# A change to a kernel

A Trainium2 kernel in raw Bass. Each change is traced through the code before it is run; then its result is given, and at the end why.

## The inputs

From the reference program:

~~~python
D_MODEL = 1024
BATCH = 1
SEQ = 1024
DEPTH = 1
HEAD_DIM = 64
Q_BLOCK = 128
NSA_HEADS = 8
NSA_KV = 1
NSA_GROUP = NSA_HEADS // NSA_KV
CMP_STRIDE = 16
CMP_LEN = 2 * CMP_STRIDE
CMP_HID = 256
SEL_BLOCK = 64
SEL_TOPK = 8
NSA_WINDOW = 512
SB_HEADS = 4
SWA_HEADS = 4
SWA_KV = 2
SWA_GROUP = SWA_HEADS // SWA_KV
SWA_WINDOW = 128
N_EXPERTS = 16
N_GROUPS = 4
EXPERTS_PER_GROUP = N_EXPERTS // N_GROUPS
TOP_K = 2
D_EXPERT = D_MODEL // 2
MOE_BLOCK = 512
N_BRANCH = 3
EPS = 1e-6
NEG = -1e30
BIG = 1e30
A_WIDTH = NSA_HEADS * HEAD_DIM
B_WIDTH = SB_HEADS * HEAD_DIM
C_WIDTH = SWA_HEADS * HEAD_DIM
IN_WIDTHS = (A_WIDTH, 6 * NSA_KV * HEAD_DIM, 3 * NSA_HEADS, 3 * B_WIDTH, C_WIDTH, 2 * SWA_KV * HEAD_DIM, N_BRANCH * D_MODEL)
N_IN = sum(IN_WIDTHS)
kernel_name = "hybrid_nsa_stickbreak_swa_moe"
f32 = jnp.float32
_drawn_inputs = setup_inputs
def setup_inputs(seed: int = 0) -> dict:
    key = jax.random.key(seed)
    ks = jax.random.split(key, 27)
    nrm = lambda k, shape, s: jax.random.normal(k, shape, f32) * s
    L, D, HD = DEPTH, D_MODEL, HEAD_DIM
    return {
        "x": nrm(ks[0], (BATCH, SEQ, D), 1.0),
        "c": nrm(ks[1], (BATCH, D), 1.0),
        "w_ada": nrm(ks[2], (L, D, 6 * D), 0.5 * D ** -0.5),
        "b_ada": nrm(ks[3], (L, 6 * D), 0.02),
        "g_norm_mix": 1.0 + nrm(ks[4], (L, D), 0.02),
        "g_norm_moe": 1.0 + nrm(ks[5], (L, D), 0.02),
        "w_in": nrm(ks[6], (L, D, N_IN), D ** -0.5),
        "cmp_pe_k": nrm(ks[7], (L, CMP_LEN, HD), 0.02),
        "cmp_w1_k": nrm(ks[8], (L, CMP_LEN * HD, CMP_HID), (CMP_LEN * HD) ** -0.5),
        "cmp_w2_k": nrm(ks[9], (L, CMP_HID, HD), CMP_HID ** -0.5),
        "cmp_pe_v": nrm(ks[10], (L, CMP_LEN, HD), 0.02),
        "cmp_w1_v": nrm(ks[11], (L, CMP_LEN * HD, CMP_HID), (CMP_LEN * HD) ** -0.5),
        "cmp_w2_v": nrm(ks[12], (L, CMP_HID, HD), CMP_HID ** -0.5),
        "nsa_q_gain": 1.0 + nrm(ks[13], (L, HD), 0.02),
        "nsa_k_gain": 1.0 + nrm(ks[14], (L, 3, HD), 0.02),
        "swa_q_gain": 1.0 + nrm(ks[15], (L, HD), 0.02),
        "swa_k_gain": 1.0 + nrm(ks[16], (L, HD), 0.02),
        "swa_sinks": nrm(ks[17], (L, SWA_HEADS), 1.0),
        "w_branch_a": nrm(ks[18], (L, A_WIDTH, D), A_WIDTH ** -0.5),
        "w_branch_b": nrm(ks[19], (L, B_WIDTH, D), B_WIDTH ** -0.5),
        "w_branch_c": nrm(ks[20], (L, C_WIDTH, D), C_WIDTH ** -0.5),
        "w_out": nrm(ks[21], (L, D, D), D ** -0.5),
        "w_router": nrm(ks[22], (D, N_EXPERTS), D ** -0.5),
        "router_bias": nrm(ks[23], (N_EXPERTS,), 0.01),
        "w_exp_gate": nrm(ks[24], (L, N_EXPERTS, D, D_EXPERT), D ** -0.5),
        "w_exp_up": nrm(ks[25], (L, N_EXPERTS, D, D_EXPERT), D ** -0.5),
        "w_exp_down": nrm(ks[26], (L, N_EXPERTS, D_EXPERT, D), D_EXPERT ** -0.5),
    }
def setup_inputs(seed=0):
    import zlib
    import numpy as np
    out = dict(_drawn_inputs(seed))
    spreads = {}
    factors = {'g_norm_mix': 6.001,
     'g_norm_moe': 2.734,
     'cmp_pe_k': 8.0,
     'cmp_w2_k': 2.855,
     'cmp_pe_v': 8.0,
     'nsa_q_gain': 8.0,
     'nsa_k_gain': 8.0,
     'swa_q_gain': 6.429,
     'swa_k_gain': 6.577,
     'swa_sinks': 187.451}
    for name, (base, spread) in spreads.items():
        noise = np.random.default_rng([zlib.crc32(name.encode()), seed]).standard_normal(out[name].shape)
        drawn = base * np.exp(spread * noise) if base else spread * noise
        out[name] = __import__('jax').numpy.asarray(drawn.astype(out[name].dtype))
    for name, factor in factors.items():
        out[name] = (out[name] * factor).astype(out[name].dtype)
    return out
~~~

## The kernel

This version passes the check below. Parts that the changes do not touch are left out, as marked.

~~~python
from contextlib import ExitStack
import numpy as np
import concourse.bass as bass
from concourse import mybir
ALU = mybir.AluOpType
ACT = mybir.ActivationFunctionType
AX = mybir.AxisListType
F32 = mybir.dt.float32
F32R = mybir.dt.float32r
BF16 = mybir.dt.bfloat16
I32 = mybir.dt.int32
U32 = mybir.dt.uint32
P = 128
BANK = 512
HD = 64
EPS = 1e-6
MASKED = -1e30
NSA_H, SB_H, SWA_H = 8, 4, 4
CMP_STRIDE, CMP_LEN, CMP_HID = 16, 32, 256
SEL_BLOCK, SEL_TOPK, NSA_WINDOW = 64, 8, 512
N_GROUPS = 4
ROW_POS, ROW_SEL, AUG = 64, 96, 112
GELU_C = 1.5957691216057308
FORCE, TAKEN, TAKEN_MIN = 1e30, 3e30, 2.5e30
SLOT = 4096
# ... lines 26 to 32 left out
        self.eng, self.sem, self.n = eng, sem, 0
# ... lines 34 to 38 left out
def hybrid_trunk(nc, x, c, w_ada, b_ada, g_norm_mix, g_norm_moe, w_in, cmp_pe_k, cmp_w1_k, cmp_w2_k, cmp_pe_v,
                 cmp_w1_v, cmp_w2_v, nsa_q_gain, nsa_k_gain, swa_q_gain, swa_k_gain, swa_sinks, w_branch_a,
                 w_branch_b, w_branch_c, w_out, w_router, router_bias, w_exp_gate, w_exp_up, w_exp_down, out):
    _, T, D = x.shape
    NT, NK = T // P, D // P
    NE, DE = w_exp_gate.shape[1], w_exp_gate.shape[3]
    A_W, B_W, C_W = NSA_H * HD, SB_H * HD, SWA_H * HD
    NC = T // CMP_STRIDE - 1
# ... lines 47 to 51 left out
    C_KC = C_QC + C_W
    C_MERGE = C_KC + C_W
# ... lines 54 to 56 left out
    win = w_in.rearrange("l (k p) n -> p (l k) n", p=P)
    wada = w_ada.rearrange("l (k p) n -> p (l k) n", p=P)
    ctx = ExitStack()
    with ctx:
        def sb(name, shape, dt=F32):
            return ctx.enter_context(nc.sbuf_tensor(name, shape, dt))
        def twice(name, shape):
            with nc.sbuf_tensor(name, shape, F32) as a:
                pass
            return a, sb(name + "_r", shape, F32R)
        def sem(name):
            return ctx.enter_context(nc.semaphore(name))
        arena = [twice(f"arena{i}", [P, 2 * SLOT]) for i in range(3)]
        def part_of(i, a=0, b=SLOT, r=0):
            return arena[i // 2][r][:, i % 2 * SLOT + a:i % 2 * SLOT + b]
        tmp = part_of(3)
        hT = part_of(4, 0, 2 * SLOT).rearrange("p (k t) -> p k t", k=NK)
# ... lines 74 to 76 left out
        heads, heads_r = twice("heads", [P, NT * NK * P])
        qaT = heads[:, :].rearrange("p (n h t) -> p n h t", n=NT, h=NSA_H)
        kv, kv_r = twice("kv", [P, 6 * T])
        kslcT, kwinT = kv[:, 0:T], kv[:, T:2 * T]
        v_slc = kv[:, 2 * T:2 * T + NT * HD].rearrange("p (n d) -> p n d", n=NT)
        v_win = kv[:, 2 * T + NT * HD:3 * T].rearrange("p (n d) -> p n d", n=NT)
        v_b = kv[:, 3 * T:5 * T].rearrange("p (n d) -> p n d", n=NT)
# ... lines 84 to 92 stand in the diff
        swa_bias = sb("swa_bias", [P, SWA_H, 2 * P])
        force = sb("force", [P, NT, NSEL])
# ... lines 95 to 103 left out
        stp = sb("stp", [P, 32])
        kcmpT, v_cmp = sb("kcmpT", [ROW_SEL, 64]), sb("v_cmp", [P, 2 * HD])
        half = sb("half", [P, NSA_H])
        psum = ctx.enter_context(nc.psum_tensor("psum", [P, 8, BANK], F32))
# ... lines 108 to 111 left out
        mod_a2, mod_b2 = mod[:, 2 * NK:3 * NK], mod[:, 3 * NK:4 * NK]
# ... lines 113 to 124 left out
        ada_ok, ada_read = sem("ada_ok"), sem("ada_read")
        tables = sem("tables")
        act_own, dve_own, pool_own = sem("act_own"), sem("dve_own"), sem("pool_own")
# ... lines 128 to 131 left out
        acc_full, acc_act, acc_dve = sem("acc_full"), sem("acc_act"), sem("acc_dve")
# ... lines 133 to 225 left out
        before = None
# ... lines 227 to 304 left out
        def evacuate_groups(eng, u, parity):
            for j, g in enumerate(u["groups"]):
                if g % 2 != parity:
                    continue
                bank, blocks = group(u, j)
# ... lines 310 to 314 left out
                elif u["kind"] == "out":
                    src, dst = bank, heads[:, (u["n"] * 2 + j) * BANK:(u["n"] * 2 + j + 1) * BANK]
                else:
                    if u["v"] >= 2:
                        eng.wait_ge(pv_done, u["v"] - 1)
                    src, dst = bank[:, 0:w], probT[u["v"] % 2][:, 4 * j * P:4 * j * P + w]
                if parity == 0:
                    ins = nc.scalar.activation(dst, src, ACT.Copy)
# ... lines 323 to 359 stand in the diff
        def branch_lo(m):
            a = m % 2 * NK * P
            return part_of(0, a, a + NK * P, r=1).rearrange("p (k n) -> p k n", k=NK)
        def branch_hi(m):
            a = (2 + m % 2) * NK * P
            return part_of(0, a, a + NK * P, r=1).rearrange("p (k n) -> p k n", k=NK)
# ... lines 366 to 372 left out
        x1 = [heads[:, i * D:(i + 1) * D] for i in range(2)]
        gated = kv[:, 2 * BANK:3 * BANK]
        xr = [heads[:, (2 + i) * D:(3 + i) * D] for i in range(2)]
        xn2, h2T = heads[:, 4 * D:5 * D], heads[:, 5 * D:6 * D].rearrange("p (k t) -> p k t", k=NK)
        wout_raw = [part_of(1), kv[:, 2 * D:6 * D]]
        wout_lo = [part_of(1, r=1), kv_r[:, 2 * D:6 * D]]
        wout_hi = [part_of(4 + i, r=1) for i in range(2)]
        y_hi, y_lo = ([part_of(3, (2 * a + i) * D, (2 * a + i + 1) * D, r=1).rearrange("p (k t) -> p k t", k=NK) for i in range(2)]
                      for a in range(2))
        wout_in = w_in_slot[0:2]
# ... lines 383 to 388 stand in the diff
        mix_full, sig_ok, mix_done, y_ok = (sem(s) for s in ("mix_full", "sig_ok", "mix_done", "y_ok"))
        xr_in = [sem("xr_in0"), sem("xr_in1")]
        out_full, x1_ok, x1_sq, x1_rstd, xn2_ok, xn2_out, xn2T_full, h2T_act, h2T_dve, rt_full = (sem(s) for s in (
            "out_full", "x1_ok", "x1_sq", "x1_rstd", "xn2_ok", "xn2_out", "xn2T_full", "h2T_act", "h2T_dve", "rt_full"))
        wr_in = sem("wr_in")
        mod_rows, mod_rows_act, x1_out = sem("mod_rows"), sem("mod_rows_act"), [sem("x1_out0"), sem("x1_out1")]
        a2_bc, b2_bc = kv[:, 0:D], kv[:, D:2 * D]
        route = [kv[:, i * P:(i + 1) * P] for i in range(12)]
# ... lines 397 to 410 left out
        score_ok, chosen_ok, rank_full, dest_ok, routing_tables = (sem(s) for s in (
# ... lines 412 to 439 left out
        def _(sp):
# ... lines 441 to 456 left out
                sp.dma_start(xt[n], x2d[n * P:(n + 1) * P, :]).then_inc(x_in[n], 16)
            for i in ORDER[5:]:
# ... lines 459 to 481 stand in the diff
            def load_branch(m):
                for w, k0, k1 in ((w_branch_a, 0, 4), (w_branch_b, 4, 6), (w_branch_c, 6, 8)):
                    sp.dma_start(branch_w(m)[:, k0:k1, :], w.rearrange("l (k p) n -> p (l k) n", p=P)[:, :, m * P:(m + 1) * P]
                                 ).then_inc(branch_in[m % 2], 16)
            def load_wout(h):
                sp.dma_start(wout_raw[h].rearrange("p (k n) -> p k n", k=NK),
                             w_out.rearrange("l (k p) n -> p (l k) n", p=P)[:, :, h * BANK:(h + 1) * BANK]).then_inc(wout_in[h], 16)
            for i in range(2):
# ... lines 490 to 496 stand in the diff
            sp.wait_ge(pv_done, n_v)
            load_z(0)
# ... lines 499 to 510 left out
            for n in range(2):
                sp.dma_start(xr[n], x2d[n * P:(n + 1) * P, :]).then_inc(xr_in[n], 16)
            load_expert(0, 0)
            load_expert(0, 2)
            for n in range(1, NT + 1):
                if 2 <= n < NT:
                    sp.wait_ge(xn2_ok, n - 1)
                    sp.dma_start(xr[n % 2], x2d[n * P:(n + 1) * P, :]).then_inc(xr_in[n % 2], 16)
# ... lines 519 to 525 stand in the diff
            sp.wait_ge(dest_ok, 1)
            for e in range(2, NE):
                b_next = sp.value_load(plan_i[0:1, NE + e - 1:NE + e], min_val=1, max_val=N_BLK - 1)
# ... lines 529 to 533 left out
        def _(pool):
# ... lines 535 to 541 left out
            pool.memset(half[:, :], -0.5).then_inc(tables, 1)
            for i, g in enumerate((nsa_q_gain, nsa_k_gain[:, 0, :], nsa_k_gain[:, 1, :], nsa_k_gain[:, 2, :],
                                   swa_q_gain, swa_k_gain)):
                for lo in ((0,) if i < 4 else (0, HD)):
                    pool.dma_start(gain[lo:lo + HD, i:i + 1], g.rearrange("o d -> d o")).then_inc(gain_in, 16)
            for a, g in enumerate((cmp_w2_k, cmp_w2_v)):
                pool.dma_start(w2[:, a, :, :], g.rearrange("o (c p) d -> p (o c) d", p=P)).then_inc(gain_in, 16)
            pool.dma_start(ga_bc[:, :], b_ada[0, 2 * D:3 * D].partition_broadcast(P)).then_inc(gain_in, 16)
            pool.dma_start(gm_bias, b_ada[0, 5 * D:6 * D].partition_broadcast(P)).then_inc(gain_in, 16)
            def row_scale(n):
# ... lines 552 to 554 left out
                pool.tensor_tensor(m, m, half[:, 0:1], ALU.pow).then_inc(x_rstd, 1)
# ... lines 556 to 558 left out
            pool.memset(heads[ROW_POS:ROW_SEL, :], 0.0).then_inc(tables, 1)
# ... lines 560 to 613 left out
            pool.tensor_tensor(stp[0:HD, 16:17], stp[0:HD, 8:9], half[0:HD, 0:1], ALU.pow).then_inc(kcmp_rstd, 1)
            pool.dma_start(sink[:, :], swa_sinks[0, :].partition_broadcast(P)).then_inc(sink_in, 16)
            pool.wait_ge(mod2_ok, 1)
            for m, r in enumerate(rides):
# ... lines 618 to 621 left out
                pool.tensor_scalar(zl[:, 0:w], zs[:, 0:w], 40.0, 0.0, ALU.subtract, ALU.max).then_inc(sb_sp, 1)
# ... lines 623 to 637 left out
            pool.affine_select(out=before_b[:, :], in_=before_b[:, :], compare_op=ALU.is_gt, fill=0.0, base=0,
                               pattern=[[1, P]], channel_multiplier=-1).then_inc(routing_tables, 1)
# ... lines 640 to 646 stand in the diff
            pool.wait_ge(spare_out, 32)
            def gather(col, n):
# ... lines 649 to 659 left out
            def expert_weights_rest(e):
                pool.wait_ge(w_hi_ok, 6 * e + 6)
                pool.tensor_tensor(ew_lo(e, 2)[:, SLOT // 2:SLOT], w_raw(e, 2)[:, SLOT // 2:SLOT], ew_hi[2][:, SLOT // 2:SLOT].bitcast(F32),
                                   ALU.subtract).then_inc(w_lo_pool, 1)
# ... lines 664 to 686 left out
        def _(act):
# ... lines 688 to 751 left out
            for s in range(4 * NT, 4 * NT + 8, 2):
# ... lines 753 to 756 left out
                act.wait_ge(acc_full, s + 1)
# ... lines 758 to 765 left out
            def out_hi(n):
                if n == 0:
                    act.wait_ge(g_full, N_GATE)
# ... lines 769 to 790 stand in the diff
                    act.wait_ge(mix_full, 6 * (m - 1))
                act.activation(branch_hi(m), branch_w(m), ACT.Copy).then_inc(bw_hi_ok, 1)
            for q, s in enumerate(slots):
                u = s["unit"]
                if u:
                    k, w = u["kind"], width(u)
# ... lines 797 to 824 left out
                if r:
                    act.wait_ge(s_full, r["s"] + 1)
# ... lines 827 to 845 stand in the diff
                    branch_weights_hi(q - SPLIT0 - (NT - 1))
            out_hi(NT - 1)
            for m in range(NK):
                act.wait_ge(z_in[m % 2], 16 * (m // 2 + 1))
                for h in range(2):
                    half = z_group(m)[:, h * 3 * BANK:(h + 1) * 3 * BANK]
                    act.activation(half, half, ACT.Sigmoid).then_inc(sig_ok, 1)
                if 1 <= m and m + 1 < NK:
                    branch_weights_hi(m + 1)
            def wout_chunk(w, c):
# ... lines 856 to 862 stand in the diff
            act.activation(wout_chunk(wout_hi, 0), wout_chunk(wout_raw, 0), ACT.Copy).then_inc(wout_hi_ok, 1)
# ... lines 864 to 867 left out
            for c in range(1, 4):
                act.activation(wout_chunk(wout_hi, c), wout_chunk(wout_raw, c), ACT.Copy).then_inc(wout_hi_ok, 1)
            mixed_hi(1)
            act.wait_ge(mod_rows, 1)
            act.activation(a2_bc.rearrange("p (a d) -> p a d", a=2), psum[:, 4:6, :], ACT.Copy).then_inc(mod_rows_act, 1)
            for n in range(NT + 1):
                if n < NT:
                    act.wait_ge(x1_ok, n + 1)
                    if n:
                        act.wait_ge(x1_rstd, n)
                    act.activation(xr[n % 2], x1[n % 2], ACT.Square, accum_out=st[:, SSX:SSX + 1]).then_inc(x1_sq, 1)
                    if n + 2 < NT:
                        mixed_hi(n + 2)
                if n:
# ... lines 882 to 889 stand in the diff
                    if b_e is not None:
                        act.wait_ge(read, b_e + 1)
                    for c in range(2):
                        cs = slice(c * SLOT // 2, (c + 1) * SLOT // 2)
                        act.activation(ew_hi[i][:, cs], w_raw(e, i)[:, cs], ACT.Copy).then_inc(w_hi_ok, 1)
            def expert_tokens_hi():
                for h in range(2):
                    act.activation(xs_hi[:, 4 * h:4 * h + 4, :], psum[:, 2 + h, :].rearrange("p (k t) -> p k t", k=4),
                                   ACT.Copy).then_inc(xs_hi_ok, 1)
            for i in range(2):
                act.wait_ge(x1_out[i], 8 * NT)
            act.wait_ge(xn2_out, 16 * NT)
            act.wait_ge(y_lo_ok, NT)
            expert_weights_hi(0, None)
            act.wait_ge(xsT_full, 2)
            expert_tokens_hi()
            act.wait_ge(dest_ok, 1)
            b_next = 0
            for e in range(NE):
                b_e, b_next = b_next, act.value_load(plan_i[0:1, NE + e + 1:NE + e + 2], min_val=1, max_val=N_BLK - 1)
                if e:
                    expert_weights_hi(e, b_e)
                with act.Fori(b_e, b_next) as j:
# ... lines 913 to 915 left out
                    act.activation(aT_hi[:, 0:2, :], psum[:, 4, 0:2 * P].rearrange("p (k t) -> p k t", k=2),
                                   ACT.Copy).then_inc(aT_hi_ok, 1)
                    act.wait_ge(aT_full, j * 2 + 2)
                    act.activation(aT_hi[:, 2:4, :], psum[:, 7, 0:2 * P].rearrange("p (k t) -> p k t", k=2),
                                   ACT.Copy).then_inc(aT_hi_ok, 1)
# ... lines 921 to 923 left out
        def _(dve):
# ... lines 925 to 948 left out
            def ada_result(u):
# ... lines 950 to 952 left out
                elif u >= 4:
                    hs = slice(u % 2 * BANK, (u % 2 + 1) * BANK)
# ... lines 955 to 1128 left out
                                          ALU.mult))
                    dve.tensor_copy(o_tok[:, A_W:A_W + B_W], psum[:, 7, C_W:]).then_inc(o_read, 1)
# ... lines 1131 to 1148 stand in the diff
            for q, s in enumerate(slots):
                n, i, u = s["n"], s["i"], s["unit"]
# ... lines 1151 to 1163 left out
                if "cmp" in s:
# ... lines 1165 to 1170 left out
                    dve.tensor_tensor(cmp_s.rearrange("p (h c) -> p h c", h=NSA_H), sc,
                                      cmp_m[:, :].unsqueeze(2).to_broadcast([P, NSA_H, NC + 1]),
                                      ALU.subtract).then_inc(cmp_in, 1)
# ... lines 1174 to 1207 left out
                if r:
# ... lines 1209 to 1212 left out
                    dve.tensor_tensor(zs[:, 0:w], zs[:, 0:w], cum[:, 0:w], ALU.subtract).then_inc(sb_arg, 1)
                r, w, m = ride(q, 0)
# ... lines 1215 to 1227 stand in the diff
                    branch_weights_lo(q - SPLIT0 - NT)
            out_lo(NT - 1)
            sums = 0
            for r in range(3 * 2 * NK):
                m, b, hf = r // 6, r // 2 % 3, r % 2
                y = yT[:, m, hf * BANK:(hf + 1) * BANK]
                sig = z_group(m)[:, r % 6 * BANK:(r % 6 + 1) * BANK]
# ... lines 1235 to 1247 left out
            def wout_rest(c):
                h, cs = c // 2, slice(c % 2 * SLOT // 2, (c % 2 + 1) * SLOT // 2)
                dve.wait_ge(wout_hi_ok, c + 1)
                dve.tensor_tensor(wout_lo[h][:, cs], wout_raw[h][:, cs], wout_hi[h][:, cs].bitcast(F32),
                                  ALU.subtract).then_inc(wout_lo_ok, 1)
# ... lines 1253 to 1261 stand in the diff
                wout_rest(c)
# ... lines 1263 to 1293 stand in the diff
            dve.wait_ge(score_ok, 1)
            own(dve.tensor_tensor(val, score, rbias[:, :].unsqueeze(1).to_broadcast([P, NT, NE]), ALU.add))
            v4 = val.rearrange("p n (g e) -> p (n g) e", g=N_GROUPS)
            NG8 = NT * N_GROUPS
            g_ = [route[6 + i // 4][:, (i % 4) * NG8:(i % 4 + 1) * NG8] for i in range(8)]
# ... lines 1299 to 1425 left out
        def _(pe):
# ... lines 1427 to 1549 left out
            def scores(u):
# ... lines 1551 to 1574 left out
                for c0 in range(0, w, BANK):
# ... lines 1576 to 1581 left out
                    mm = pe.matmul(b[:, c0:c1], lhs, keys[:, k0 + c0:k0 + c1], start=True, stop=not masks)
                    for j, (m, c) in enumerate(masks):
                        mm = pe.matmul(b[:, c:c + P], identb[:, :], m[:, :], start=False, stop=(j == len(masks) - 1))
                mm.then_inc(s_full, 1)
            def transposes(u):
# ... lines 1587 to 1601 left out
                for j, g in enumerate(u["groups"]):
                    bank, blocks = group(u, j)
# ... lines 1604 to 1611 left out
            def values(u):
# ... lines 1613 to 1624 left out
                if k == "cmp":
                    for g in range(NSA_H // 2):
                        mm = pe.matmul(psum[:, 6, g * P:(g + 1) * P], pt[:, g * P:(g + 1) * P], v_cmp[:, :],
                                       start=True, stop=True)
                    mm.then_inc(pv_done, 1)
                    return
                bank, c = {"win": (7, h), "slc": (6, h), "swa": (7, h), "sb": (7, SWA_H + h)}[k]
                for j in range(u["nb"]):
                    t = u["lo"] + j
                    if k in ("win", "slc"):
                        v = (v_win if k == "win" else v_slc)[:, t, :]
                    elif k == "swa":
                        v = v_c[:, t, (h // 2) * HD:(h // 2 + 1) * HD]
                    else:
                        v = v_b[:, t, h * HD:(h + 1) * HD]
                    mm = pe.matmul(psum[:, bank, c * HD:(c + 1) * HD], pt[:, j * P:(j + 1) * P], v,
# ... lines 1641 to 1674 stand in the diff
                    if u is not s["ride"]:
                        scores(u)
# ... lines 1677 to 1692 left out
            pe.wait_ge(z_ok, N_GATE)
            for r in range(3 * 2 * NK):
                m, b, hf = r // 6, r // 2 % 3, r % 2
# ... lines 1696 to 1703 left out
                bank, ns = psum[:, 2 * (r % 4) + 1, :], slice(hf * 4, (hf + 1) * 4)
                for k in range(k0, k1):
                    pe.matmul(bank, branch_hi(m)[:, k, :], o_hi[:, ns, k, :], start=(k == k0), stop=False)
                    pe.matmul(bank, branch_hi(m)[:, k, :], o_lo[:, ns, k, :], start=False, stop=False)
                if r % 6 == 0:
                    pe.wait_ge(bw_lo_ok, m + 1)
                for k in range(k0, k1):
# ... lines 1711 to 1718 stand in the diff
            for i, m in enumerate((mod_a2, mod_b2)):
                for k in range(NK):
                    mm = pe.matmul(psum[:, 4 + 2 * i + k // 4, (k % 4) * P:(k % 4 + 1) * P], m[:, k:k + 1].to_broadcast([P, P]),
                                   ident[:, :], start=True, stop=True)
            mm.then_inc(mod_rows, 1)
            pe.wait_ge(wr_in, 32)
            for n in range(NT + 2):
                if n < NT:
                    if n >= 2:
# ... lines 1728 to 1756 stand in the diff
            pe.wait_ge(h2T_dve, NT)
            router(NT - 1)
# ... lines 1759 to 1762 left out
            for a in range(2 * NT):
                if a % NT == 0:
                    pe.wait_ge(hot_ok, a // NT + 1)
                mm = pe.matmul(psum[:, 6, 0:N_BLK], hot_p[:, a, :], hot_t[:, a, :], start=(a == 0), stop=(a == 2 * NT - 1))
            mm.then_inc(slot_full, 1)
            pe.wait_ge(hot_w_ok, 1)
            for a in range(2 * NT):
                mm = pe.matmul(psum[:, 4, 0:N_BLK], hot_p[:, a, :], hot_b[:, a, :], start=(a == 0), stop=(a == 2 * NT - 1))
            mm.then_inc(slot_w_full, 1)
# ... lines 1772 to 1776 left out
            def project_tokens(i, e, w_hi, w_lo, full):
# ... lines 1778 to 1783 left out
                for k in range(NK):
                    if k % 4 == 0:
                        pe.wait_ge(w_lo_ok, c1 + k // 4 + 1)
                    mm = pe.matmul(out, xs_hi[:, k, :], w_lo[:, k, :], start=False, stop=(k == NK - 1))
                mm.then_inc(full, 1)
# ... lines 1789 to 1796 left out
            for e in range(NE):
                b_e, b_next = b_next, pe.value_load(plan_i[0:1, NE + e + 1:NE + e + 2], min_val=1, max_val=N_BLK - 1)
                hi, lo = [as_k(ew_hi[i], i) for i in range(3)], [as_k(ew_lo(e, i), i) for i in range(3)]
                with pe.Fori(b_e, b_next) as j:
# ... lines 1801 to 1814 left out
                    for k in range(4):
# ... lines 1816 to 1821 left out
                        for h in range(2):
                            hs = slice(h * BANK, (h + 1) * BANK)
# ... lines 1824 to 1826 left out
                    for k in range(4):
                        for h in range(2):
                            mm = pe.matmul(psum[:, 5 + h, :], aT_lo[:, k, :], hi[2][:, k, h * BANK:(h + 1) * BANK],
                                           start=False, stop=(k == 3))
                    mm.then_inc(y_full, 1)
# ... lines 1832 to 1838 stand in the diff
        arrays[f"in_{name}_dram"] = a
        args.append(nc.dram_tensor(f"in_{name}_dram", a.shape, mybir.dt.from_np(a.dtype), kind="ExternalInput").ap())
    b, t, d = inputs["x"].shape
    args.append(nc.dram_tensor("out_0_dram", (b, t + P, d), F32, kind="ExternalOutput").ap())
    hybrid_trunk(nc, *args)
    return np.ascontiguousarray(run_bass_kernel_spmd(nc, [arrays], core_ids=[0]).results[0]["out_0_dram"][:, :t])
~~~

## The check

Each version is built for the chip and then run in the instruction-level simulator with its race detector on. The run must end, and the outputs must be finite and agree with the reference within bounds. A version can fail by a data race, a semaphore race, a deadlock, NaN or inf, wrong values, a read of memory that it has not written, or a refusal by the build. The simulator fills memory that was never written with NaN and refuses most reads of bytes that still belong to an earlier tile. The race detector takes semaphore waits and drains, with what follows from them, as order. Queue order serves between TensorE's matmuls and transposes, except in the row-tile case below; on another engine it does not order a compute instruction's write after an earlier compute instruction's read, whatever the distance. It also counts as data races, when nothing orders them, two engines on one PSUM bank and 32-partition quadrant, reads included; two matmuls from different row tiles of one tiling mode into one bank and quadrant; and two Pool instructions in which different Q7 cores both read or both write the same 16 partitions, the cores being counted from each operand's start partition. A wait on an engine's compute instruction covers its earlier compute instructions. Most reads of SBUF or PSUM bytes last written under another tensor's name are refused, padding included.

## Change 1, to the kernel above

~~~diff
--- before.py
+++ after.py
@@ -84,9 +84,7 @@
         v_c = kv[:, 5 * T:6 * T].rearrange("p (n d) -> p n d", n=NT)
         bc, bc_r = twice("bc", [P, 8 * T])
         qbT, kbT, qcT, kcT = (bc[:, 2 * T * i:2 * T * (i + 1)].rearrange("p (g t) -> p g t", g=2) for i in range(4))
-        gab, gab_r = twice("gab", [P, SLOT])
-        ga_bc, gm_bc = gab[:, 0:D], gab[:, D:2 * D]
-        hT_r = part_of(4, 0, 2 * SLOT, r=1).rearrange("p (k t) -> p k t", k=NK)
+        ga_bc, gm_bc = sb("ga_bc", [P, D]), sb("gm_bc", [P, D])
         ident, identb, ones_f = sb("ident", [P, P]), sb("identb", [P, P], BF16), sb("ones_f", [P, P])
         tri_causal, tri_low, tri_strict = (sb(f"tri_{s}", [P, P], BF16) for s in ("causal", "low", "strict"))
         stair = sb("stair", [P, 120], BF16)
@@ -323,37 +321,17 @@
                 else:
                     ins = nc.vector.tensor_copy(dst, src)
                 ins.then_inc(t_free[parity], 1)
-        N_GATE, FILL0, SPLIT_SLOTS = 3 * 2 * NK, 2, 2
-        SPLIT0 = FILL0 + 3 * N_GATE + SPLIT_SLOTS + 1
+        N_GATE, FILL0 = 3 * 2 * NK, 2
+        SPLIT0 = FILL0 + 3 * N_GATE + 1
         GATE_BANK = psum[:, 3, :]
-        def gate_piece(i, r):
-            u, kh = divmod(i, 2)
-            a = u % 2 * NK * P + kh * NK // 2 * P
-            return part_of(0, a, a + NK // 2 * P, r=r).rearrange("p (k n) -> p k n", k=NK // 2)
-        gate_w = [part_of(0, i * NK * P, (i + 1) * NK * P).rearrange("p (k n) -> p k n", k=NK) for i in range(2)]
-        gate_hi = [part_of(0, (4 + i) * NK // 2 * P, (5 + i) * NK // 2 * P, r=1).rearrange("p (k n) -> p k n", k=NK // 2) for i in range(2)]
+        gate_w = [part_of(0, i * NK * P, (i + 1) * NK * P).rearrange("p (k n) -> p k n", k=NK) for i in range(3)]
         z_stage = [part_of(0, 3 * NK * P + i * BANK, 3 * NK * P + (i + 1) * BANK) for i in range(2)]
-        hT_half = [hT[:, :, i * BANK:(i + 1) * BANK] for i in range(2)]
-        hT_lo = [hT_r[:, :, i * BANK:(i + 1) * BANK] for i in range(2)]
-        hT_hi = [gab_r[:, :].rearrange("p (k t) -> p k t", k=NK), hT_lo[0]]
-        gate_in, branch_in = [sem(f"gate_in{i}") for i in range(2)], [sem(f"branch_in{i}") for i in range(2)]
-        g_full, z_ok, gate_first = sem("g_full"), sem("z_ok"), sem("gate_first")
-        gw_hi_ok, gw_lo_ok, h_hi_ok, h_lo_ok = (sem(s) for s in ("gw_hi_ok", "gw_lo_ok", "h_hi_ok", "h_lo_ok"))
-        gab_out, gab_in = sem("gab_out"), sem("gab_in")
-        gab_dram = nc.dram_tensor("gab_dram", [P, 2 * D], F32, kind="Internal").ap()
+        gate_in, branch_in = [sem(f"gate_in{i}") for i in range(3)], [sem(f"branch_in{i}") for i in range(2)]
+        g_full, z_ok = sem("g_full"), sem("z_ok")
         z_out, z_in = [sem("z_out0"), sem("z_out1")], [sem("z_in0"), sem("z_in1")]
-        def gate_of(g):
-            hf, t = divmod(g, N_GATE // 2)
-            m, b = divmod(t, 3)
-            return hf, m, b
         def gate_steps(q):
-            d, mid = q - FILL0, 3 * N_GATE // 2
-            if mid <= d < mid + SPLIT_SLOTS:
-                return 0, None
-            if d >= mid:
-                d -= SPLIT_SLOTS
-            g, c = divmod(d, 3)
-            return (g, c) if 0 <= g < N_GATE else (0, None)
+            g, c = divmod(q - FILL0, 3)
+            return (g, ((0, 1, 2), (3, 4, 5), (6, 7))[c]) if 0 <= g < N_GATE else (g, ())
         def branch_w(m):
             a = m % 2 * NK * P
             return part_of(0, a, a + NK * P).rearrange("p (k n) -> p k n", k=NK)
@@ -383,6 +361,9 @@
         wout_n = [w_count[slot_n[i][-1]] + 16 for i in range(2)]
         wout_hi_ok, wout_lo_ok, y_hi_ok, y_lo_ok = (sem(s) for s in ("wout_hi_ok", "wout_lo_ok", "y_hi_ok", "y_lo_ok"))
         wr, rbias = sb("wr", [P, NK, NE]), sb("rbias", [P, NE])
+        wr_a2, rt_bias = sb("wr_a2", [P, NK, NE]), sb("rt_bias", [P, NE])
+        wr_a2_ok, rt_bias_full, rt_read = sem("wr_a2_ok"), sem("rt_bias_full"), sem("rt_read")
+        logits = heads[:, 6 * D:6 * D + P]
         N_BLK = 2 * T // P + NE
         xn_dram = nc.dram_tensor("xn_dram", [T + P, D], F32, kind="Internal").ap()
         z_dram = nc.dram_tensor("z_dram", [NK, P, 6 * BANK], F32, kind="Internal").ap()
@@ -459,23 +440,20 @@
                 if i == L_ADA2 + 1:
                     sp.wait_ge(xT_full, 4)
                 load(i)
-            sp.wait_ge(ada_read, 5)
-            sp.dma_start(gab_dram, gab[:, 0:2 * D]).then_inc(gab_out, 16)
-            def load_gate(g):
-                hf, m, b = gate_of(g)
-                sp.dma_start(gate_w[g % 2], win[:, :, C_MERGE + b * D + m * P:C_MERGE + b * D + (m + 1) * P]
-                             ).then_inc(gate_in[g % 2], 16)
+            def load_gate(t):
+                m, b = divmod(t, 3)
+                sp.dma_start(gate_w[t % 3], win[:, :, C_MERGE + b * D + m * P:C_MERGE + b * D + (m + 1) * P]
+                             ).then_inc(gate_in[t % 3], 16)
             sp.wait_ge(cmp_pe, HID_FULL)
-            for g in range(2):
-                load_gate(g)
+            for t in range(3):
+                load_gate(t)
             sp.dma_start(wr[:, :, :], w_router.rearrange("(k p) e -> p k e", p=P)).then_inc(wr_in, 16)
             sp.dma_start(rbias[:, :], router_bias.partition_broadcast(P)).then_inc(wr_in, 16)
             for g in range(N_GATE):
-                hf, m, b = gate_of(g)
                 sp.wait_ge(z_ok, g + 1)
-                sp.dma_start(z_dram[m, :, (2 * b + hf) * BANK:(2 * b + hf + 1) * BANK], z_stage[g % 2]).then_inc(z_out[g % 2], 16)
-                if g + 2 < N_GATE:
-                    load_gate(g + 2)
+                sp.dma_start(z_dram[g // 6, :, g % 6 * BANK:(g % 6 + 1) * BANK], z_stage[g % 2]).then_inc(z_out[g % 2], 16)
+                if g % 2 and g // 2 + 3 < N_GATE // 2:
+                    load_gate(g // 2 + 3)
                 if g == 0:
                     sp.dma_start(xn_dram[T:T + P, :], x2d[0:P, :]).then_inc(spare_out, 16)
                     sp.dma_start(out2d[T:T + P, :], x2d[0:P, :]).then_inc(spare_out, 16)
@@ -490,7 +468,6 @@
                 sp.wait_ge(z_out[i], 8 * N_GATE)
             load_branch(0)
             load_branch(1)
-            sp.dma_start(gab[:, 0:2 * D], gab_dram).then_inc(gab_in, 16)
             def load_z(m):
                 sp.dma_start(z_group(m), z_dram[m]).then_inc(z_in[m % 2], 16)
             sp.wait_ge(t_full, n_g)
@@ -519,7 +496,7 @@
                 sp.wait_ge(xn2_ok, n)
                 sp.dma_start(xn_dram[(n - 1) * P:n * P, :], xn2).then_inc(xn2_out, 16)
                 sp.dma_start(out2d[(n - 1) * P:n * P, :], x1[(n - 1) % 2]).then_inc(x1_out[(n - 1) % 2], 16)
-            sp.wait_ge(out_full, NT)
+            sp.wait_ge(out_full, 2 * NT)
             load_expert(0, 1)
             for i in range(3):
                 load_expert(1, i)
@@ -640,7 +617,7 @@
             for n in range(NT):
                 pool.wait_ge(x1_sq, n + 1)
                 one(pool.tensor_scalar(stp[:, 0:1], st[:, SSX:SSX + 1], 1.0 / D, EPS, ALU.mult, ALU.add))
-                pool.tensor_tensor(stp[:, 1:2], stp[:, 0:1], half[:, 0:1], ALU.pow).then_inc(x1_rstd, 1)
+                pool.tensor_tensor(stp[:, 1 + n:2 + n], stp[:, 0:1], half[:, 0:1], ALU.pow).then_inc(x1_rstd, 1)
             pool.wait_ge(xn2_out, 16 * NT)
             for i in range(2):
                 pool.wait_ge(x1_out[i], 8 * NT)
@@ -769,22 +746,6 @@
                 for g in out_of[n]["groups"]:
                     wait_evacuated(act, g)
                 act.activation(o_hi[:, n, :, :], o_raw[:, n, :, :], ACT.Copy).then_inc(o_hi_ok, 1)
-            def tokens_hi(hf):
-                act.wait_ge(gab_out, 16)
-                for kh in range(2):
-                    ks = slice(4 * kh, 4 * kh + 4)
-                    if hf == 0:
-                        act.wait_ge(acc_full, 4 * NT + 8)
-                    else:
-                        act.wait_ge(g_full, N_GATE // 2)
-                    act.activation(hT_hi[hf][:, ks, :], hT_half[hf][:, ks, :], ACT.Copy).then_inc(h_hi_ok, 1)
-            def gate_weights_hi(i):
-                u, kh = divmod(i, 2)
-                act.wait_ge(gate_in[u % 2], 16 * (u // 2 + 1))
-                act.activation(gate_hi[kh], gate_piece(i, 0), ACT.Copy).then_inc(gw_hi_ok, 1)
-            tokens_hi(0)
-            gate_weights_hi(0)
-            gate_weights_hi(1)
             def branch_weights_hi(m):
                 act.wait_ge(branch_in[m % 2], 16 * 3 * (m // 2 + 1))
                 if m >= 2:
@@ -827,19 +788,12 @@
                     if m:
                         act.wait_ge(pb_ok, m)
                     act.activation(zs[:, 0:w], score_buf(r)[:, 0:w], ACT.Copy).then_inc(sb_z, 1)
-                g, c = gate_steps(q)
-                if c == 0 and g + 1 < N_GATE:
-                    act.wait_ge(gate_first, g + 1)
-                    gate_weights_hi(2 * g + 2)
-                if c == 2:
+                g, ks = gate_steps(q)
+                if NK - 1 in ks:
                     act.wait_ge(g_full, g + 1)
                     if g >= 2:
                         act.wait_ge(z_out[g % 2], 16 * (g // 2))
                     act.activation(z_stage[g % 2], GATE_BANK, ACT.Copy).then_inc(z_ok, 1)
-                    if g + 1 == N_GATE // 2:
-                        tokens_hi(1)
-                    if g + 1 < N_GATE:
-                        gate_weights_hi(2 * g + 3)
                 if 0 <= q - SPLIT0 < NT - 1:
                     out_hi(q - SPLIT0)
                 elif 0 <= q - SPLIT0 - (NT - 1) < 2:
@@ -856,7 +810,7 @@
                 return w[c // 2][:, c % 2 * SLOT // 2:(c % 2 + 1) * SLOT // 2]
             def mixed_hi(n):
                 if n >= 2:
-                    act.wait_ge(out_full, n - 1)
+                    act.wait_ge(out_full, 2 * n - 2)
                 act.activation(y_hi[n % 2], yT[:, :, n * P:(n + 1) * P], ACT.Copy).then_inc(y_hi_ok, 1)
             act.wait_ge(mix_full, 3 * 2 * NK)
             act.wait_ge(wout_in[0], wout_n[0])
@@ -882,8 +836,8 @@
                     act.wait_ge(xn2T_full, n)
                     act.activation(h2T[:, 4:8, :], psum[:, 5, :].rearrange("p (k t) -> p k t", k=4),
                                    ACT.Copy).then_inc(h2T_act, 1)
-            act.wait_ge(rt_full, NT)
-            act.activation(route[0], psum[:, 6, 0:P], ACT.Sigmoid).then_inc(score_ok, 1)
+            act.wait_ge(rt_read, NT)
+            act.activation(route[0], logits, ACT.Sigmoid).then_inc(score_ok, 1)
             def expert_weights_hi(e, b_e):
                 for i, read in enumerate((gate_full, up_full, y_full)):
                     act.wait_ge(expert_w[3 * (e % 2) + i], e // 2 * 16 + 16)
@@ -1131,18 +1085,6 @@
             def out_lo(n):
                 dve.wait_ge(o_hi_ok, n + 1)
                 dve.tensor_tensor(o_lo[:, n, :, :], o_raw[:, n, :, :], o_hi[:, n, :, :].bitcast(F32), ALU.subtract).then_inc(o_lo_ok, 1)
-            def tokens_lo(hf):
-                for kh in range(2):
-                    ks = slice(4 * kh, 4 * kh + 4)
-                    dve.wait_ge(h_hi_ok, 2 * hf + kh + 1)
-                    dve.tensor_tensor(hT_lo[hf][:, ks, :], hT_half[hf][:, ks, :], hT_hi[hf][:, ks, :].bitcast(F32),
-                                      ALU.subtract).then_inc(h_lo_ok, 1)
-            def gate_weights_lo(i):
-                dve.wait_ge(gw_hi_ok, i + 1)
-                dve.tensor_tensor(gate_piece(i, 1), gate_piece(i, 0), gate_hi[i % 2].bitcast(F32), ALU.subtract).then_inc(gw_lo_ok, 1)
-            tokens_lo(0)
-            gate_weights_lo(0)
-            gate_weights_lo(1)
             def branch_weights_lo(m):
                 dve.wait_ge(bw_hi_ok, m + 1)
                 dve.tensor_tensor(branch_lo(m), branch_w(m), branch_hi(m).bitcast(F32), ALU.subtract).then_inc(bw_lo_ok, 1)
@@ -1215,13 +1157,6 @@
                 if r:
                     dve.wait_ge(sb_z, m + 1)
                     dve.tensor_scalar(zc[:, 0:w], zs[:, 0:w], 40.0, None, ALU.min).then_inc(sb_zc, 1)
-                g, c = gate_steps(q)
-                if c == 0 and g:
-                    gate_weights_lo(2 * g + 1)
-                if c == 1 and g + 1 < N_GATE:
-                    gate_weights_lo(2 * g + 2)
-                if c == 2 and g + 1 == N_GATE // 2:
-                    tokens_lo(1)
                 if 1 <= q - SPLIT0 < NT:
                     out_lo(q - SPLIT0 - 1)
                 elif 0 <= q - SPLIT0 - NT < 2:
@@ -1253,9 +1188,8 @@
             def mixed_lo(n):
                 dve.wait_ge(y_hi_ok, n + 1)
                 if n >= 2:
-                    dve.wait_ge(out_full, n - 1)
+                    dve.wait_ge(out_full, 2 * n - 2)
                 dve.tensor_tensor(y_lo[n % 2], yT[:, :, n * P:(n + 1) * P], y_hi[n % 2].bitcast(F32), ALU.subtract).then_inc(y_lo_ok, 1)
-            dve.wait_ge(gab_in, 16)
             dve.wait_ge(y_ok, 4 * NK)
             mixed_lo(0)
             for c in range(4):
@@ -1263,31 +1197,43 @@
             mixed_lo(1)
             dve.wait_ge(mod_rows, 1)
             own(dve.tensor_copy(b2_bc.rearrange("p (a d) -> p a d", a=2), psum[:, 6:8, :]))
+            dve.wait_ge(wr_in, 32)
+            dve.tensor_tensor(wr_a2[:, :, :], wr[:, :, :], mod_a2.unsqueeze(2).to_broadcast([P, NK, NE]), ALU.mult).then_inc(wr_a2_ok, 1)
+            def router_logits(n):
+                dve.wait_ge(rt_full, n + 1)
+                dve.scalar_tensor_tensor(logits[:, n * NE:(n + 1) * NE], psum[:, 6 + n % 2, n * NE:(n + 1) * NE], stp[:, 1 + n:2 + n],
+                                         rt_bias[:, :], ALU.mult, ALU.add).then_inc(rt_read, 1)
             for n in range(NT + 1):
                 if n < NT:
-                    dve.wait_ge(out_full, n + 1)
                     dve.wait_ge(xr_in[n % 2], 16 * (n // 2 + 1))
-                    if n:
-                        dve.wait_ge(xn2_ok, n)
                     if n >= 2:
                         dve.wait_ge(x1_out[n % 2], 16 * (n // 2))
-                    t2 = x1[n % 2].rearrange("p (a d) -> p a d", a=2)
-                    own(dve.tensor_tensor(t2, psum[:, 2 * (n % 2):2 * (n % 2) + 2, :],
-                                          ga_bc[:, :].rearrange("p (a d) -> p a d", a=2), ALU.mult))
-                    dve.tensor_tensor(x1[n % 2], x1[n % 2], xr[n % 2], ALU.add).then_inc(x1_ok, 1)
+                    for h in range(2):
+                        hs = slice(h * BANK, (h + 1) * BANK)
+                        dve.wait_ge(out_full, 2 * n + h + 1)
+                        own(dve.tensor_tensor(x1[n % 2][:, hs], psum[:, 2 * (n % 2) + h, :], ga_bc[:, hs], ALU.mult))
+                        ins = dve.tensor_tensor(x1[n % 2][:, hs], x1[n % 2][:, hs], xr[n % 2][:, hs], ALU.add)
+                    ins.then_inc(x1_ok, 1)
                     if n + 2 < NT:
                         mixed_lo(n + 2)
                 if n:
+                    m = n - 1
                     dve.wait_ge(xn2T_full, n)
                     dve.tensor_copy(h2T[:, 0:4, :], psum[:, 4, :].rearrange("p (k t) -> p k t", k=4)).then_inc(h2T_dve, 1)
-                if n < NT:
-                    dve.wait_ge(x1_rstd, n + 1)
-                    if n:
-                        dve.wait_ge(xn2_out, 16 * n)
+                    dve.wait_ge(x1_rstd, n)
+                    dve.wait_ge(x1_ok, n)
+                    if m:
+                        dve.wait_ge(xn2_out, 16 * m)
                     else:
                         dve.wait_ge(mod_rows_act, 1)
-                    own(dve.scalar_tensor_tensor(xn2, x1[n % 2], stp[:, 1:2], a2_bc, ALU.mult, ALU.mult))
+                    own(dve.scalar_tensor_tensor(xn2, x1[m % 2], stp[:, 1 + m:2 + m], a2_bc, ALU.mult, ALU.mult))
                     dve.tensor_tensor(xn2, xn2, b2_bc, ALU.add).then_inc(xn2_ok, 1)
+                if n == 2:
+                    dve.wait_ge(rt_bias_full, 1)
+                    own(dve.tensor_copy(rt_bias[:, :], psum[:, 7, BANK - NE:BANK]))
+                if n >= 2:
+                    router_logits(n - 2)
+            router_logits(NT - 1)
             score, val, t_a, oh1, oh2, t_b = r3[0], r3[1], r3[2], r3[3], r3[4], r3[5]
             dve.wait_ge(routing_tables, 1)
             dve.wait_ge(wr_in, 32)
@@ -1641,34 +1587,18 @@
                                    start=(j == 0), stop=(j == u["nb"] - 1))
                 mm.then_inc(pv_done, 1)
             def gate_matmuls(q):
-                g, c = gate_steps(q)
-                if c is None:
-                    return
-                hf = gate_of(g)[0]
-                hi, lo = hT_hi[hf], hT_lo[hf]
-                if c == 0:
-                    pe.wait_ge(h_lo_ok, 2 * hf + 2)
-                    pe.wait_ge(gw_hi_ok, 2 * g + 1)
-                    if g:
-                        pe.wait_ge(z_ok, g)
-                    for k in range(4):
-                        pe.matmul(GATE_BANK, gate_hi[0][:, k, :], hi[:, k, :], start=(k == 0), stop=False)
-                        mm = pe.matmul(GATE_BANK, gate_hi[0][:, k, :], lo[:, k, :], start=False, stop=False)
-                    mm.then_inc(gate_first, 1)
-                elif c == 1:
-                    pe.wait_ge(gw_lo_ok, 2 * g + 1)
-                    for k in range(4):
-                        pe.matmul(GATE_BANK, gate_piece(2 * g, 1)[:, k, :], hi[:, k, :], start=False, stop=False)
-                    pe.wait_ge(gw_hi_ok, 2 * g + 2)
-                    for k in range(4):
-                        pe.matmul(GATE_BANK, gate_hi[1][:, k, :], hi[:, 4 + k, :], start=False, stop=False)
-                else:
-                    for k in range(4):
-                        pe.matmul(GATE_BANK, gate_hi[1][:, k, :], lo[:, 4 + k, :], start=False, stop=False)
-                    pe.wait_ge(gw_lo_ok, 2 * g + 2)
-                    for k in range(4):
-                        mm = pe.matmul(GATE_BANK, gate_piece(2 * g + 1, 1)[:, k, :], hi[:, 4 + k, :], start=False, stop=(k == 3))
-                    mm.then_inc(g_full, 1)
+                g, ks = gate_steps(q)
+                t, hf = divmod(g, 2)
+                for k in ks:
+                    if k == 0:
+                        if hf == 0:
+                            pe.wait_ge(gate_in[t % 3], 16 * (t // 3 + 1))
+                        if g:
+                            pe.wait_ge(z_ok, g)
+                    mm = pe.matmul(GATE_BANK, gate_w[t % 3][:, k, :], hT[:, k, hf * BANK:(hf + 1) * BANK],
+                                   start=(k == 0), stop=(k == NK - 1))
+                    if k == NK - 1:
+                        mm.then_inc(g_full, 1)
             waiting = None
             for q, s in enumerate(slots):
                 for u in s["S"]:
@@ -1711,8 +1641,10 @@
                     mm = pe.matmul(bank, branch_lo(m)[:, k, :], o_hi[:, ns, k, :], start=False, stop=(k == k1 - 1))
                 mm.then_inc(mix_full, 1)
             def router(n):
+                if n >= 2:
+                    pe.wait_ge(rt_read, n - 1)
                 for k in range(NK):
-                    mm = pe.matmul(psum[:, 6, n * NE:(n + 1) * NE], h2T[:, k, :], wr[:, k, :],
+                    mm = pe.matmul(psum[:, 6 + n % 2, n * NE:(n + 1) * NE], h2T[:, k, :], wr_a2[:, k, :],
                                    start=(k == 0), stop=(k == NK - 1))
                 mm.then_inc(rt_full, 1)
             pe.wait_ge(y_ok, 4 * NK)
@@ -1728,29 +1660,45 @@
                         pe.wait_ge(x1_ok, n - 1)
                     pe.wait_ge(y_hi_ok, n + 1)
                     pe.wait_ge(y_lo_ok, n + 1)
-                    for h in range(2):
+                    bank = [psum[:, 2 * (n % 2) + h, :] for h in range(2)]
+                    def out_high(h):
                         w = wout_hi[h].rearrange("p (k n) -> p k n", k=NK)
                         for k in range(NK):
                             if n == 0 and k % 4 == 0:
                                 pe.wait_ge(wout_hi_ok, 2 * h + k // 4 + 1)
-                            pe.matmul(psum[:, 2 * (n % 2) + h, :], y_hi[n % 2][:, k, :], w[:, k, :], start=(k == 0), stop=False)
-                            pe.matmul(psum[:, 2 * (n % 2) + h, :], y_lo[n % 2][:, k, :], w[:, k, :], start=False, stop=False)
-                    for h in range(2):
+                            pe.matmul(bank[h], y_hi[n % 2][:, k, :], w[:, k, :], start=(k == 0), stop=False)
+                            pe.matmul(bank[h], y_lo[n % 2][:, k, :], w[:, k, :], start=False, stop=False)
+                    def out_low(h):
                         w = wout_lo[h].rearrange("p (k n) -> p k n", k=NK)
                         for k in range(NK):
                             if n == 0 and k % 4 == 0:
                                 pe.wait_ge(wout_lo_ok, 2 * h + k // 4 + 1)
-                            mm = pe.matmul(psum[:, 2 * (n % 2) + h, :], y_hi[n % 2][:, k, :], w[:, k, :], start=False,
-                                           stop=(k == NK - 1))
-                    mm.then_inc(out_full, 1)
+                            mm = pe.matmul(bank[h], y_hi[n % 2][:, k, :], w[:, k, :], start=False, stop=(k == NK - 1))
+                        mm.then_inc(out_full, 1)
+                    out_high(0)
+                    if n:
+                        out_low(0)
+                        out_high(1)
+                    else:
+                        out_high(1)
+                        out_low(0)
+                    out_low(1)
                 if 1 <= n <= NT:
-                    if n >= 2:
+                    if n == 1:
+                        pe.wait_ge(x1_ok, 1)
+                        for k in range(NK):
+                            mm = pe.matmul(psum[:, 7, BANK - NE:BANK], mod_b2[:, k:k + 1].to_broadcast([P, P]), wr[:, k, :],
+                                           start=(k == 0), stop=(k == NK - 1))
+                        mm.then_inc(rt_bias_full, 1)
+                        pe.wait_ge(wr_a2_ok, 1)
+                        pe.wait_ge(mod_rows_act, 1)
+                    else:
                         pe.wait_ge(h2T_act, n - 1)
                         pe.wait_ge(h2T_dve, n - 1)
                         router(n - 2)
-                    pe.wait_ge(xn2_ok, n)
+                    pe.wait_ge(x1_ok, n)
                     for k in range(NK):
-                        ins = pe.transpose(psum[:, 4 + k // 4, (k % 4) * P:(k % 4 + 1) * P], xn2[:, k * P:(k + 1) * P],
+                        ins = pe.transpose(psum[:, 4 + k // 4, (k % 4) * P:(k % 4 + 1) * P], x1[(n - 1) % 2][:, k * P:(k + 1) * P],
                                            ident[:, :])
                     ins.then_inc(xn2T_full, 1)
             pe.wait_ge(h2T_act, NT)
@@ -1832,7 +1780,7 @@
 def kernel(**inputs):
     import concourse.bacc as bacc
     from concourse.bass_utils import run_bass_kernel_spmd
-    nc = bacc.Bacc("TRN2", target_bir_lowering=False, num_devices=1, dynamic_dma_scratch_size=8192)
+    nc = bacc.Bacc("TRN2", target_bir_lowering=False, num_devices=1)
     arrays, args = {}, []
     for name in NAMES:
         a = np.ascontiguousarray(inputs[name])
~~~

### Trace

1. Hunks in order.
- Tiles: `gab` and `gab_r` go, `ga_bc` and `gm_bc` become two [P, D] tensors, and `hT_r` goes.
- Gates: the hi/lo buffers, their semaphores and `gab_dram` go; `gate_w` has three slots, `gate_in` has three semaphores, and `SPLIT0` drops by 2.
- New: `wr_a2`, `rt_bias`, `wr_a2_ok`, `rt_bias_full`, `rt_read`, `logits` in `heads`.
- SP: three-slot gate loads, z store addressing, no `gab` spill, final wait `out_full` at 2*NT.
- Pool: x1 rstd goes to column 1+n of `stp`.
- ACT: gate splits go, `mixed_hi` waits 2n-2, the sigmoid reads `logits` after `rt_read`.
- DVE: gate splits go, x1 is made in halves, xn2 moves one trip later, and `wr_a2`, the `rt_bias` copy and `router_logits` are new.
- PE: plain fp32 gate matmuls, a router in banks 6 and 7, two `out_full` counts per block, a bias matmul in bank 7, transposes of x1.
- Build call: the explicit 8192 scratch argument goes.

2. Does the space fit? `gab` with its alias took 4096*4 = 16384 B; the two new tensors take 8192 B. The larger default scratch, 16 KiB by the Trainium skill's SBUF page, adds 8192 B. `wr_a2` is 8*16*4 = 512 B and `rt_bias` is 64 B, so the net growth is about 576 B. The printed large tensors give arena 98304, heads 32768, kv 24576, bc 32768 and gains 8192, which is 196608 of about 212,800. The small tensors are partly left out, so the total cannot be formed; the growth is small.

3. Gate slots. Weight t=0 feeds g=0 and 1, and t=3 reuses slot 0. SP loads t=3 at g=1, after `z_ok` reaches 2. ACT gives that only after `g_full` 2, the last matmul of t=0. For g=3, t=4 goes to slot 1 after `z_ok` 4. For g=41, `g // 2 + 3` = 23 loads the last weight, and g=43 gives 24, which is not below 24. PE waits `gate_in[t % 3]` at 16*(t//3+1): t=3 waits 32, and t=23 waits 128 on slot 2. The counts agree.

4. Gate bank and stages. At c=0 PE waits `z_ok` g before it rewrites bank 3. ACT waits `z_out[g % 2]` at 16*(g//2): for g=2 that is 16, stage 0 stored once. Three 1024-column weights end at 3072, where `z_stage` begins, so they do not overlap. z goes to group g//6, column g%6, with t=3m+b and hf=g%2, hence 2b+hf, the same position as before. FILL0 + 3*48 = 146 ends before SPLIT0 = 147. Both operands are F32 names, hT and gate_w, so no alias name is read.

5. Output projection. Block n has counts 2n+1 and 2n+2. For n=0 PE runs high 0, high 1, low 0, low 1; for n=1 it runs high 0, low 0, high 1, low 1. Each `out_low` increments once. DVE waits 2n+h+1 and reads bank 2*(n%2)+h, while PE is on the other half's bank. `mixed_hi(2)` waits 2, both halves of block 0; `mixed_hi(7)` waits 12, block 5. PE at n=2 waits `x1_ok` 1 before it returns to banks 0 and 1. SP waits 16 at the end, and 8 blocks give 16.

6. Is x1 safe under its new readers? PE transposes x1[(n-1)%2] after `x1_ok` n. DVE rewrites slot 0 at trip 2; trip 1 waited `xn2T_full` 1, and its xn2 read was followed by `own`. The store is covered by `x1_out[0]` 16. ACT's Square reads x1[0], and `x1_rstd` 1, which DVE awaited at trip 1, depends on it. The removed `xn2_ok` wait is thereby replaced.

7. Router algebra. h2 = x1*rstd*a2 + b2, so the logits are rstd*(x1 @ (a2*wr)) + b2 @ wr. `wr_a2` multiplies per (p, k), and the broadcast `mod_b2` lhsT gives b2 @ wr on every partition. `scalar_tensor_tensor` has one PSUM tensor input and a [P, 1] SBUF scalar, which is allowed. `stp` columns 1 to 8 hold the eight rstd values, each already awaited by DVE. The mathematics holds.

8. Transpose banks 4 and 5. At n=1 PE waits `mod_rows_act` 1, so ACT has read the a2 rows. At n=2 it waits `h2T_act` 1 and `h2T_dve` 1. Writing h2T at DVE trip n follows `xn2T_full` n, which follows router(n-2) on PE's queue. This closes.

9. Bank 7 at first use. DVE's `b2_bc` copy reads banks 6 and 7; the bias matmul waits `x1_ok` 1, which is later on DVE than that copy. Its output goes to `psum[:, 7, BANK - NE:BANK]`, and DVE waits `rt_bias_full` 1 before it reads.

10. Who protects that DVE read from the next PE write to bank 7? router(1) runs at PE trip n=3 into `psum[:, 6 + n % 2, n * NE:(n + 1) * NE]`, bank 7, columns 16 to 31. Its own wait is under `if n >= 2`, so router(1) has none. Before it, PE trip 3 waits `x1_ok` 2, `y_hi_ok` 4, `y_lo_ok` 4, `h2T_act` 2 and `h2T_dve` 2.

11. Place these on DVE. Trip 2 runs in this order: x1 block 2 with `x1_ok` 3, mixed_lo(4), wait `xn2T_full` 2, h2T copy with `h2T_dve` 2, wait `x1_rstd` 2, wait `xn2_out` 16, two xn2 instructions with `xn2_ok` 2, and only then `own(dve.tensor_copy(rt_bias[:, :], psum[:, 7, BANK - NE:BANK]))`. `y_lo_ok` 4 came from mixed_lo(3) in trip 1. So every DVE count that PE awaits precedes the copy.

12. Does ACT bring the order indirectly? `h2T_act` 2 comes in ACT trip 2, after `x1_ok` 3, `x1_rstd` 2, mixed_hi(4) with `out_full` 6, and `xn2T_full` 2. None depends on the copy or on `rt_read`. Pool's `x1_rstd` 2 depends on `x1_sq` 2 only. No path leads from the copy to router(1).

13. The columns, 496 to 511 against 16 to 31, do not overlap, so the values survive a start flag that clears bits only. The PSUM page of the Trainium skill, however, makes bank and quadrant the unit of conflict: a TensorE write and a VectorE read of one bank need a semaphore even at disjoint columns. Both accesses cover all 128 partitions. Also, DVE first waits for a DMA store and two full-width xn2 instructions, while PE may go straight to router(1) once `h2T_dve` is 2.

14. Later routers. router(2) at PE trip 4 waits `rt_read` 1, after DVE has read bank 6; router(3) waits `rt_read` 2 before bank 7. DVE's router_logits(0) at trip 2 reads bank 6 while PE writes bank 7. No deadlock shows: `rt_read` 1 needs `rt_full` 1 from PE trip 2. ACT's sigmoid waits 8, and eight `rt_read` increments occur.

15. Forecast. The gate path, the output path and the algebra come through clean. The unordered pair is the DVE `rt_bias` copy from bank 7 and the router(1) matmuls into bank 7, with no wait between them on any schedule. The expected first failure is a reported PSUM bank race. A refusal for space is a smaller possibility.

Verdict before the run: it fails with a data race (chance of passing: 7 in 100).

### Result

The version failed with a data race.

~~~text
PsumBankConflict: PSUM bank conflict (core 0): DVE READ(psum) and the earlier PE WRITE(psum) both use PSUM bank 7, partitions 0-31, and nothing orders them: the earlier instruction is PE instruction #3761 and engine DVE is only synchronized with PE instructions through #3711.
Prior Instruction I-13949 :  PE Matmult out=[dt.float32@psum_set+3600:[[4096, 128], [1, 16]]] in=[dt.float32@wr_a2_set+16:[[128, 128], [1, 16]], dt.float32@heads_set+5248:[[8192, 128], [1, 128]]] start_tensor_calc=False stop_tensor_calc=False tile_size=(128, 128) tile_position=(0, 0) 
Current Instruction I-7377 : DVE TensorCopy wait:S[rt_bias_full]>=1 out=[dt.float32@rt_bias_set:[[16, 128], [1, 16]]] in=[dt.float32@psum_set+4080:[[4096, 128], [1, 16]]]  update:S[dve_own]++1
~~~

## Trying a fix

Steps 9 to 13 found it: the DVE copy to `rt_bias` (I-7377, offset 4080) and the PE matmul of router(1) (I-13949, #3761, offset 3600) share bank 7, DVE being synchronized only through #3711. The copy can be made to precede a DVE count that PE awaits before router(1); trip 1, ahead of `h2T_dve`, supplies that.

~~~diff
--- before.py
+++ after.py
@@ -1219,4 +1219,7 @@
                 if n:
                     m = n - 1
+                    if n == 1:
+                        dve.wait_ge(rt_bias_full, 1)
+                        own(dve.tensor_copy(rt_bias[:, :], psum[:, 7, BANK - NE:BANK]))
                     dve.wait_ge(xn2T_full, n)
                     dve.tensor_copy(h2T[:, 0:4, :], psum[:, 4, :].rearrange("p (k t) -> p k t", k=4)).then_inc(h2T_dve, 1)
@@ -1229,7 +1232,4 @@
                     own(dve.scalar_tensor_tensor(xn2, x1[m % 2], stp[:, 1 + m:2 + m], a2_bc, ALU.mult, ALU.mult))
                     dve.tensor_tensor(xn2, xn2, b2_bc, ALU.add).then_inc(xn2_ok, 1)
-                if n == 2:
-                    dve.wait_ge(rt_bias_full, 1)
-                    own(dve.tensor_copy(rt_bias[:, :], psum[:, 7, BANK - NE:BANK]))
                 if n >= 2:
                     router_logits(n - 2)
~~~

`h2T_dve` 1 now follows the copy on DVE, and PE awaits `h2T_dve` 1 in trip 2 and 2 in trip 3, both before router(1). No deadlock arises: the bias matmul needs only `x1_ok` 1 from DVE trip 0, beyond waits already met. Later bank 7 writes wait on `rt_read`. No semaphore or space is added. The remaining risk is a hidden fault after this point, such as a left-out user of the bytes under `logits`. Chance of passing: 87 in 100.

The patched version failed with a data race.

~~~text
RaceCondition: Single-core race (core 0)
WRITE(heads_r) without proper synchronization with prior op READ(heads) which is Activation instruction #749, but this WRITE is only synchronized with Activation instructions through #748.
Prior Instruction I-3877 : ACT Activation wait:S[rt_read]>=8 out=[dt.float32@kv_set:[[6144, 128], [1, 128]]] in=[dt.float32@heads_set+6144:[[8192, 128], [1, 128]], 0, 1, 0] func=ActivationFunctionType.Sigmoid  update:S[score_ok]++1
Current Instruction I-3887 : ACT Activation out=[dt.float32r@heads_r_set+6144:[[8192, 128], [1, 2048]]] in=[dt.float32@arena0_set+6144:[[8192, 128], [1, 2048]], 0, 1, 0] func=ActivationFunctionType.Copy  update:S[w_hi_ok]++1
~~~

### A second try, on top of the first

The first fault is gone; the run shows another that it hid. The ACT `Copy` I-3887, a weight chunk of `expert_weights_hi(0, None)`, writes 2048 columns of `heads_r` from 6144. The ACT `Sigmoid` I-3877, instruction #749, reads 128 columns of `heads` from 6144, and the write is synchronized only through #748. The change set this off: its `logits` stand at `heads[:, 6 * D:6 * D + P]`, that is 6144 to 6271, and its sigmoid reads them there instead of from PSUM. ACT's later waits, on `x1_out`, `xn2_out`, `y_lo_ok` and the expert load, do not depend on the sigmoid, and queue order does not order an ACT write after an earlier ACT read. A repair can supply completion of the sigmoid before that copy. ACT can wait on `score_ok`, which the sigmoid increments, leaving the placement unchanged.

~~~diff
--- before.py
+++ after.py
@@ -839,4 +839,5 @@
             act.wait_ge(rt_read, NT)
             act.activation(route[0], logits, ACT.Sigmoid).then_inc(score_ok, 1)
+            act.wait_ge(score_ok, 1)
             def expert_weights_hi(e, b_e):
                 for i, read in enumerate((gate_full, up_full, y_full)):
~~~

`score_ok` reaches 1 when the sigmoid completes, so every later ACT write into `heads_r` follows the read. The wait cannot deadlock: the instruction before it on the same queue supplies the count. The DVE writes of `logits` are ordered before by `rt_read` 8, and the router's `h2T` reads by `rt_full` 8 behind it. DVE's table writes into `kv` follow `score_ok` too. What remains is a further hidden fault in the expert part, whose addressing is partly left out. Chance of passing: 87 in 100.

The patched version passed the check.

The run confirms that both reported pairs are now ordered and that no further fault shows in the check; the patched version was not run on a chip. It cures both faults with completions and keeps the change whole. It gives up some freedom: DVE waits for the bias matmul before its first `h2T` copy, and ACT for its sigmoid. The copy could also stand at the end of DVE trip 1, and the ACT wait directly before `expert_weights_hi(0, None)`.

## Why change 1 failed

The first rule, in the check and in the PSUM page of the Trainium skill, is bank and quadrant, not columns. The base kernel kept all router output in bank 6 and had no bias copy, so nothing there needed this order. By that page a real overlap on a chip raises `PSUM_COLLISION` and mostly gives the reader wrong data, so a chip could be harmed (not run).

The second fault falls under the check's rule that queue order on ACT does not order a write after an earlier read. In the base kernel the sigmoid read its input from PSUM, so the expert weight copies had no such read in `heads` to follow. How a chip would treat this second pair was not tried.

The trace in hindsight. The forecast named the first failure rightly, but step 15 spoke of one unordered pair, and the change held a second. Steps 10 to 12 decided the first: the waits of PE trip 3, the place of the copy behind every DVE count among them, and the absence of a path through ACT or Pool. Step 14 checked the counts of the sigmoid but did not ask what ACT writes after the sigmoid has read `logits`, and the second run found a fault at that place. The space doubt of step 2, which rested on left-out small tensors, is settled, since the version was built and simulated. The first failing run did not settle the clean findings on gates, transposes and router algebra; the patched version passed the check with those parts unchanged.

To carry over. When a change starts to alternate an output between PSUM banks and parks another result in one of them, check that each read of the parked result precedes a count which the next writer of that bank awaits, even where the columns are disjoint. When it parks a result in reused SBUF bytes, check also that the next write there is ordered after the last read by a wait or an explicit drain, directly or through other waits, even on the same engine.
